# A change to a kernel

A Trainium2 kernel in raw Bass. Each change is traced through the code before it is run; then its result is given, and at the end why.

## The inputs

From the reference program:

~~~python
D_MODEL = 1024
BATCH = 1
SEQ = 512
DEPTH = 2
CHUNK = 64
HEAD_DIM = 64
ROPE_THETA = 10000.0
EPS = 1e-6
NEG = -1e30
SWA_WINDOW = 128
SWA_CHUNKS = SWA_WINDOW // CHUNK
SWA_Q_HEADS = 8
SWA_KV_HEADS = 2
SWA_GROUP = SWA_Q_HEADS // SWA_KV_HEADS
SWA_WIDTH = SWA_Q_HEADS * HEAD_DIM
SWA_KV_WIDTH = SWA_KV_HEADS * HEAD_DIM
SSM_WIDTH = 256
SSM_GROUP_CH = 16
SSM_GROUPS = SSM_WIDTH // SSM_GROUP_CH
SSM_STATE = 64
SSM_DT_MIN = 1e-3
SSM_DT_MAX = 1e-1
FOX_HEADS = 4
FOX_WIDTH = FOX_HEADS * HEAD_DIM
FOX_BLOCK = 128
MIX_WIDTH = SWA_WIDTH + SSM_WIDTH + FOX_WIDTH
D_FF = 2816
IN_SIZES = (SWA_WIDTH, SWA_KV_WIDTH, SWA_KV_WIDTH, SSM_WIDTH, FOX_WIDTH, FOX_WIDTH, FOX_WIDTH, FOX_HEADS)
IN_WIDTH = sum(IN_SIZES)
IN_SPLITS = tuple(int(s) for s in np.cumsum(IN_SIZES)[:-1])
MIX_SPLITS = (SWA_WIDTH, SWA_WIDTH + SSM_WIDTH)
kernel_name = "hymba_swa_s5_fox_macaron_trunk"
~~~

The reference program's inputs, by name, type and shape:

~~~text
x: float32 [1, 512, 1024]
norm_gains: float32 [2, 6, 1024]
ffn1_gate: float32 [2, 1024, 2816]
ffn1_up: float32 [2, 1024, 2816]
ffn1_down: float32 [2, 2816, 1024]
w_in: float32 [2, 1024, 1796]
swa_sinks: float32 [2, 8]
ssm_lambda_re: float32 [2, 16, 64]
ssm_lambda_im: float32 [2, 16, 64]
ssm_log_dt: float32 [2, 16]
ssm_b_re: float32 [2, 16, 64, 16]
ssm_b_im: float32 [2, 16, 64, 16]
ssm_c_re: float32 [2, 16, 16, 64]
ssm_c_im: float32 [2, 16, 16, 64]
ssm_d: float32 [2, 256]
ssm_glu_w: float32 [2, 256, 256]
ssm_glu_b: float32 [2, 256]
fox_f_bias: float32 [2, 4]
mix_norm_gain: float32 [2, 1024]
w_out: float32 [2, 1024, 1024]
ffn2_gate: float32 [2, 1024, 2816]
ffn2_up: float32 [2, 1024, 2816]
ffn2_down: float32 [2, 2816, 1024]
~~~

## The kernel

This version passes the check below. Parts that the changes do not touch are left out, as marked.

~~~python
from contextlib import ExitStack
import numpy as np
import concourse.bass as bass
from concourse import mybir
F32 = mybir.dt.float32
F32R = mybir.dt.float32r
BF16 = mybir.dt.bfloat16
I32 = mybir.dt.int32
ALU = mybir.AluOpType
ACT = mybir.ActivationFunctionType
AX = mybir.AxisListType
P = 128
SEQ = 512
D_MODEL = 1024
DEPTH = 2
N_MLOAD = 2
D_FF = 2816
KD = D_MODEL // P
KF = D_FF // P
KH = KF // 2
TOK = SEQ // P
HD = 64
SWA_HEADS, FOX_HEADS = 8, 4
SWA_PAIRS, FOX_PAIRS = SWA_HEADS // 2, FOX_HEADS // 2
QA0, KA0, VA0, US0, QC0, KC0, VC0, FC0, IN_W = 0, 512, 640, 768, 1024, 1280, 1536, 1792, 1796
STATES = 64
ST = 16 * STATES // P
EPS = 1e-6
NEG = -1e30
SCALE = HD ** -0.5
LAG_N, LAG_T, LAG_PV = 2, 3, 4
PROBS = 3
CL = 8
NCH = SEQ // CL
GROUPS = 16
# ... lines 36 to 45 stand in the diff
U_GU1 = 0
U_DOWN1 = U_GU1 + N_GU
U_IN = U_DOWN1 + N_DOWN
# ... lines 49 to 51 left out
U_LAYER = U_DOWN2 + N_DOWN
# ... lines 53 to 90 left out
def ahead(s, i):
    pi = s % 3
# ... lines 93 to 100 left out
def last_item(pr):
    return (pr + 1) * TOK if pr < SWA_PAIRS else SWA_PAIRS * TOK + (pr - SWA_PAIRS + 1) * 2 * TOK
K_ID, K_CAUSAL, K_SWA, K_COS, K_SIN = 0, 128, 256, 512, 1024
K_ALL = 1536
# ... lines 105 to 111 stand in the diff
    k = np.arange(P)[None, :]
    t[:, K_ID:K_ID + P] = np.eye(P, dtype=np.float32)
    t[:, K_CAUSAL:K_CAUSAL + P] = np.where(k <= q, 0.0, NEG)
    t[:, K_SWA:K_SWA + P] = np.where((q < 64) & (k >= 64), 0.0, NEG)
    t[:, K_SWA + P:K_SWA + 2 * P] = np.where((q < 64) & (k >= 64), NEG, 0.0)
    inv = (np.float32(10000.0) ** (-np.arange(0, HD, 2, dtype=np.float32) / np.float32(HD))).astype(np.float32)
    ang = np.arange(SEQ, dtype=np.float32)[:, None] * inv[None, :]
# ... lines 119 to 123 left out
def build(nc, x, norm_gains, ffn1_gate, ffn1_up, ffn1_down, w_in, swa_sinks, lam_re, lam_im, log_dt,
# ... lines 125 to 131 left out
    with ExitStack() as ctx:
        def sb(name, shape, dt=F32):
            return ctx.enter_context(nc.sbuf_tensor(name, shape, dt))
        def sem(name):
            return ctx.enter_context(nc.semaphore(name))
        hT = sb("hT", [P, KD, SEQ])
        xl = sb("xl", [P, KD, SEQ], F32R)
        with ExitStack() as alias:
            yF = alias.enter_context(nc.sbuf_tensor("yF", [P, KD, SEQ], F32))
        xh = sb("xh", [P, KD, SEQ], F32R)
        raw = sb("raw", [P, RAW_SLOTS, KH, P])
# ... lines 143 to 147 left out
        sig = sb("sig", [P, 2, SEQ])
        full = sb("full", [P, 2, SEQ])
# ... lines 150 to 152 left out
        prm = sb("prm", [P, R_A])
        ident = sb("ident", [P, P])
        identb = sb("identb", [P, P], BF16)
        maskb = sb("maskb", [P, K_COS - K_CAUSAL], BF16)
        ones = sb("ones", [P, P])
        eps_t = sb("eps_t", [P, 1])
        ln_t = sb("ln_t", [P, 1])
        sinks = sb("sinks", [P, DEPTH, SWA_HEADS])
        nsinks = sb("nsinks", [P, DEPTH, SWA_HEADS])
        fbias = sb("fbias", [P, DEPTH])
        ssm = sb("ssm", [P, 18, DEPTH * ST])
        dskT = sb("dskT", [P, GROUPS])
        rotc = sb("rotc", [P, 2, ST, NCH])
        dec = sb("dec", [P, ST, NCH])
        wk = sb("wk", [P, 5, ST])
        stat = sb("stat", [P, PROBS, 8])
# ... lines 169 to 174 stand in the diff
            at("hh_head", [P, H_FREE, SEQ])
            bbd = at("bbd", [P, 2, ST, CL, 16])
            prod = at("prod", [P, 2, ST, CL, 16])
# ... lines 178 to 201 left out
        with ExitStack() as alias:
            cmat = alias.enter_context(nc.sbuf_tensor("cmat", [P, 2, ST, P], F32))
# ... lines 204 to 223 left out
        ps = [ctx.enter_context(nc.psum_tensor(f"ps{b}", [P, SEQ], F32)) for b in range(8)]
        S_BANK, PT_BANK, PV_BANK, Y_BANK = (2, 3), 4, 0, (5, 7)
        SET_BANK = (4, 5)
        BU_BANK, POST_BANK, PRE_BANK = (6, 7), 6, 7
        DOWN = (4, 5)
        GLU_BANK = (5, 7)
        BRANCH = ((6, 0, 3, 4 * P), (5, 4, 5, 2 * P), (7, 6, 7, 2 * P))
# ... lines 231 to 233 left out
        unit_done = sem("unit_multiplied")
# ... lines 235 to 246 left out
        h_new = sem("residual_tile_ready")
# ... lines 248 to 256 left out
        x_hi = sem("input_tile_hi_ready")
        x_rdy = sem("input_tile_split_ready")
        dve_c = sem("vector_step")
        act_c = sem("scalar_step")
        pool_c = sem("pool_step")
# ... lines 262 to 268 stand in the diff
        s_set2 = sem("params_transposed")
        s_xt = sem("input_transposed")
        s_ssm = sem("ssm_scalars_ready")
        s_act0 = sem("ssm_function_done")
# ... lines 273 to 332 left out
        def w_high(slot, k0, k1):
            return wh[:, slot, k0:k1, :] if slot < SPLIT_SLOTS else (whx, whq, whr)[slot - SPLIT_SLOTS][:, k0:k1, :]
        def w_low(slot, k0, k1):
            return wl[:, slot, k0:k1, :] if slot < SPLIT_SLOTS else (wlx, wlq, wlr)[slot - SPLIT_SLOTS][:, k0:k1, :]
        def w_tile(high, slot, k):
# ... lines 338 to 356 stand in the diff
                sp.dma_start(dst, src).then_inc(landed[slot], 16)
# ... lines 358 to 364 stand in the diff
                with sp.Fori(0, KD // 2) as j:
                    for i in range(4):
                        rows = slice((i % 2) * KH * P, (i % 2 + 1) * KH * P)
                        load(l * U_LAYER + j * 4 + base_down + i, i, raw[:, i, :, :],
                             down[bass.ds(l, 1), rows, bass.ds(j * (2 * P) + (i // 2) * P, P)]
                             .rearrange("a (k p) f -> p (a k) f", p=P))
            def mixer_params(l):
                sp.wait_ge(y_used, l * (3 * KD) + KD + 2)
                sp.dma_start(view2(cosr[:, :, :]), const[:, K_COS:K_ALL]).then_inc(m_load, 16)
                sp.dma_start(gluw[:, :, :], glu_w[bass.ds(l, 1)].rearrange("a (k p) n -> p (a k) n", p=P)).then_inc(m_load, 16)
# ... lines 375 to 391 left out
            for t in range(TOK):
                sp.wait_ge(s_rowc, TOK + t + 1)
                sp.dma_start(out[0, t * P:(t + 1) * P, :],
                             yF[:, 2 * t:2 * t + 2, :].rearrange("p a n -> p (a n)")).then_inc(s_out, 16)
            sp.wait_ge(s_out, 16 * TOK)
# ... lines 397 to 415 stand in the diff
                return pe.matmul(bank, w_tile(False, slot, kw), xh[:, kx, :], start=False, stop=last)
            def unit_x(n, slot, bank, k0=0, nk=KD):
                pe.wait_ge(w_split, n + RAW_SLOTS + 1)
                for k in range(nk):
                    mm = three(bank, slot, k, k0 + k, k0 + k == 0, k0 + k == KD - 1)
# ... lines 421 to 429 stand in the diff
                            pe.wait_ge(w_split, cols[u][0] + RAW_SLOTS + 1)
                    for k in ks:
                        pe.wait_ge(x_hi, xn * KD + k + 1)
                        for u in us_:
                            bank = ps[u][:, :]
                            pe.matmul(bank, w_tile(True, cols[u][1], k), xh[:, k, :], start=(k == 0), stop=False)
                            pe.matmul(bank, w_tile(False, cols[u][1], k), xh[:, k, :], start=False, stop=False)
                        pe.wait_ge(x_rdy, xn * KD + k + 1)
                        for u in us_:
                            mm = pe.matmul(ps[u][:, :], w_tile(True, cols[u][1], k), xl[:, k, :], start=False, stop=(k == KD - 1))
                            if k == KD - 1:
                                mm.then_inc(unit_done, cols[u][2])
            def pre_norm(s):
                pe.wait_ge(sq_sum, (s + 1) * (KD - 1))
                pe.matmul(ps[PRE_BANK][:, :], ones[:, :], acc[:, :], start=True, stop=True).then_inc(pre_mm, 1)
# ... lines 445 to 454 left out
            def ssm_matrix(l, step):
                if step >= 2:
                    pe.wait_ge(z_ev, l * STEPS + step - 1)
                bank = ps[SET_BANK[step % 2]]
                if step == 0:
                    pe.wait_ge(z_bc, (l + 1) * (16 * 9))
                    for ri in range(2):
                        for T in range(2):
                            mm = pe.transpose(bank[:, (ri * 2 + T) * P:(ri * 2 + T + 1) * P], cnat[:, ri, T, :], ident[:, :])
                elif step <= 4:
                    pe.wait_ge(z_vd, l * 12 + 6)
                    ri, th = (step - 1) // 2, (step - 1) % 2
                    for t in range(4):
                        mm = pe.transpose(bank[:, t * P:(t + 1) * P],
                                          bbd[:, ri, th * 4 + t, :, :].rearrange("p i c -> p (i c)"), ident[:, :])
                else:
                    pe.wait_ge(z_ev, l * STEPS + step)
                    for t in range(ST):
                        for ri in range(2):
                            for h in range(2):
                                r = slice(64 * h, 64 * h + 64)
                                mm = pe.matmul(ps[SET_BANK[h]][:, t * 16:t * 16 + 16],
                                               bbd[r, ri, t, :, :].rearrange("p i c -> p (i c)"),
                                               cT[r, ri, t, :], start=(ri == 0), stop=(ri == 1), skip_group_check=True)
                                if t == ST - 1 and ri == 1 and h == 0:
                                    mm.then_inc(g_mm, 1)
                mm.then_inc(z_mm, 1)
            def ffn(l, base_gu, base_down, f_ffn, d_base):
                pi = 2 * f_ffn
                tiles = l * (2 * KF) + f_ffn * KF
# ... lines 485 to 490 stand in the diff
                    unit_x(n0 + u, gu_slot(u), ps[2 * gu_pair(u // 2) + u % 2][:, :])
                def four(j, step_of, first=False):
                    for i in range(4):
                        if i % 2 == 0:
                            pe.wait_ge(gu_free, tiles + 3 + i // 2 if first else j * 2 + (tiles + i // 2 + 1))
# ... lines 496 to 498 left out
                def steps(j):
# ... lines 500 to 508 left out
                def down_pair(j, peeled):
                    for i in range(4):
# ... lines 511 to 518 left out
                        for k in range(KH):
# ... lines 520 to 522 left out
                            mm = pe.matmul(bank, wl[:, slot, k, :], Hh[:, f, :], start=False, stop=(f == KF - 1))
# ... lines 524 to 528 left out
            def mixer(l):
# ... lines 530 to 540 left out
                def project_half(m, half):
# ... lines 542 to 546 left out
                    for k in range(half * (KD // 2), (half + 1) * (KD // 2)):
                        mm = three(ps[b][:, :], in_slot(u), k, k, k == 0, k == KD - 1)
                    if half:
                        mm.then_inc(unit_done, 1)
                def values(v):
# ... lines 552 to 554 left out
                    for t in range(TOK):
                        mm = pe.transpose(ps[PT_BANK][:, t * P:(t + 1) * P], vT[:, t * P:(t + 1) * P], ident[:, :])
                    mm.then_inc(vt_mm, 1)
                def ssm_in():
# ... lines 559 to 561 left out
                    for t in range(ST):
                        for h in range(2):
                            for ri in range(2):
                                mm = pe.matmul(ps[BU_BANK[ri]][64 * h:64 * h + 64, t * NCH:(t + 1) * NCH],
# ... lines 566 to 630 left out
                def attend(n):
# ... lines 632 to 640 left out
                    for a in (range(2) if kind == "swa" else [h % 2]):
                        for b, kt in enumerate(keys):
# ... lines 643 to 646 left out
                            mm = pe.matmul(ps[PV_BANK][64 * a:64 * a + 64, i * P:(i + 1) * P], v,
# ... lines 648 to 661 left out
                def glu():
                    pe.wait_ge(y_ld, (l + 1) * 16)
                    for m in range(2):
                        for k in range(2):
                            mm = pe.matmul(ps[GLU_BANK[m]][:, :], gluw[:, k, m * P:(m + 1) * P], us[:, k, :],
                                           start=(k == 0), stop=(k == 1))
                        mm.then_inc(gl_mm, 1)
                def out_part(d0, ks):
                    n = l * U_LAYER + U_OUT + d0
                    for k in ks:
# ... lines 672 to 679 left out
                        for d in (d0, d0 + 1):
                            mm = three(ps[out_bank(d)][:, :], out_slot(d), k, k, k == 0, k == KD - 1)
# ... lines 682 to 734 left out
            for half in range(2):
                pe.wait_ge(h_new, KD + DEPTH * 3 * KD - (4 if half == 0 else 0))
                for t in range(TOK):
                    for k in range(4):
                        mm = pe.transpose(ps[2 * t + half][:, k * P:(k + 1) * P],
                                          hT[:, 4 * half + k, t * P:(t + 1) * P], ident[:, :])
# ... lines 741 to 761 stand in the diff
                act.activation(w_high(slot, k0, nk), raw[:, slot4, 0:nk - k0, :], ACT.Copy).then_inc(w_hi, 1)
            def split_unit(n, slot, nk=KD, occupant=2, k0=0):
                split(n, n // 4, n % 4, slot, nk, occupant, k0)
            def split_ahead(s, i):
                n, slot, k0, k1, since = ahead(s, i)
                split_unit(n, slot, k1, since, k0)
            def root(total, width, r, lns, ln_count, done):
                act.activation(r, total, ACT.Ln, bias=eps_t[:, :], scale=1.0 / width).then_inc(lns, 1)
                act.wait_ge(lns, ln_count)
                act.activation(r, r, ACT.Exp, scale=-0.5).then_inc(done, 1)
            def post_norm(s):
                if s + 1 < 3 * DEPTH:
                    for i in third(s + 1):
                        split_ahead(s + 1, i)
                act.wait_ge(post_sum, s + 1)
                root(ps[POST_BANK][:, :], D_MODEL, rstd[:, :], ln_rdy, s * 2 + 2, post_r)
                if s + 1 < 3 * DEPTH:
# ... lines 779 to 792 stand in the diff
                split_ahead(s, fourth(s) + 2)
            def square_out(dn, last_unit, bank):
                act.wait_ge(unit_done, last_unit + SPLIT_SLOTS + 1)
                act.wait_ge(y_used, dn + 1)
                act.activation(sq[:, bank % 2, :], ps[bank][:, :], ACT.Square).then_inc(sq_rdy, 1)
            def ssm_matrix(l, step):
                act.wait_ge(z_mm, l * STEPS + step + 1)
                bank = ps[SET_BANK[step % 2]]
                if step == 0:
                    for ri in range(2):
                        for h in range(2):
                            r = slice(64 * h, 64 * h + 64)
                            src = bank[r, ri * 2 * P:(ri + 1) * 2 * P].rearrange("p (t g c) -> p t g c", g=2, c=16)
                            last = act.activation(cT[r, ri, :, :], src[:, :, h, :], ACT.Copy, scale=-1.0 if ri else 1.0)
                            last.then_inc(z_ev if ri and h else act_c, 1)
                elif step <= 4:
                    if step == 2:
                        act.wait_ge(z_zero, (l + 1) * 64)
                    if step >= 3:
                        act.wait_ge(z_st[step % 2], l * 32 + 16)
                    act.activation(evict[:, step % 2, :], bank[:, :], ACT.Copy).then_inc(z_ev, 1)
                else:
                    act.wait_ge(g_mm, l + 1)
                    for h in range(2):
                        act.activation(resp[:, :, :].rearrange("p (t h) c -> p t h c", h=2)[:, :, h, :],
                                       ps[SET_BANK[h]][:, 0:P].rearrange("p (t c) -> p t c", c=16),
                                       ACT.Copy).then_inc(z_ev if h else act_c, 1)
            def ffn(l, base_gu, base_down, f_ffn, d_base):
                def sigmoid(fn, between=None):
# ... lines 822 to 825 left out
                    act.activation(e, e, ACT.Exp, scale=-1.0).then_inc(si_a, 1)
                    act.wait_ge(si_a, fn * 4 + 2)
                    act.activation(e, e, ACT.Ln, bias=ones[:, 0:1]).then_inc(si_a, 1)
# ... lines 829 to 831 left out
                    act.activation(e, e, ACT.Exp).then_inc(si_a, 1)
                def high(fn, b, f_slice):
                    act.wait_ge(h_full, fn + 1)
                    act.activation(Hh[:, f_slice, :], full[:, b:b + 1, :], ACT.Copy).then_inc(h_hi, 1)
                tiles = l * (2 * KF) + f_ffn * KF
                n0 = l * U_LAYER + base_gu
                for f in range(4):
                    sigmoid(tiles + f, (lambda: split_unit(n0 + 6 + f, gu_slot(6 + f))) if f else None)
                    if f == 0:
                        act.wait_ge(unit_done, n0 + 3 + SPLIT_SLOTS + 1)
                        high(tiles, 0, bass.ds(0, 1))
                        split_unit(n0 + 6, gu_slot(6))
                    if f:
# ... lines 845 to 850 stand in the diff
                            sigmoid(f + tiles)
                        else:
# ... lines 853 to 860 stand in the diff
                if f_ffn == 0:
                    for j in range(3, SET_J):
                        four(j, steps(j), 0, l + 1 if j == SET_J - 1 else None)
                with act.Fori(3 if f_ffn else SET_J, KF // 2) as j:
                    four(j, {})
                fn = tiles + KF - 1
# ... lines 867 to 883 left out
            def mixer(l):
# ... lines 885 to 947 left out
                def square(d):
                    if d < 4:
                        src = qa[:, d, :]
                        act.wait_ge(o_free, l * N_PAIRS + d + 1)
                    elif d < 6:
                        src = yB[:, d - 4, :]
                        act.wait_ge(gl_v, l * 6 + d + 1)
                    else:
                        src = qf[:, 2 * (d - 6), :]
# ... lines 957 to 966 left out
                def branch_root(b):
                    bank, _, _, width = BRANCH[b]
# ... lines 969 to 976 left out
                for s in range(N_ITEMS + LAG_PV):
# ... lines 978 to 998 left out
                    if s - 1 in GELU_AT:
                        T = GELU_AT.index(s - 1)
# ... lines 1001 to 1019 left out
                n = l * U_LAYER + U_OUT
                for d in range(KD):
                    for i in SPLIT_BEHIND.get(d, ()):
                        split_unit(n + i, out_slot(i), KD, {4: 3, 5: 5}.get(i, 2))
                    if d == 7:
# ... lines 1025 to 1033 stand in the diff
                post_norm(l * 3)
                pre_norm(l * 3 + 1)
                mixer(l)
                post_norm(l * 3 + 1)
# ... lines 1038 to 1040 left out
            for half in range(2):
                for t in range(TOK):
                    act.wait_ge(s_row, half * TOK + t + 1)
                    if half == 0 and t == 0:
                        act.wait_ge(h_new, KD + DEPTH * 3 * KD)
                    act.activation(yF[:, 2 * t + half, :], ps[2 * t + half][:, :], ACT.Copy).then_inc(s_rowc, 1)
        @block.vector
        def _(dve):
            V = nc.vector
            steps = [0]
            def link(ins):
                steps[0] += 1
                ins.then_inc(dve_c, 1)
                dve.wait_ge(dve_c, steps[0])
            dve.sem_inc(w_split, RAW_SLOTS)
            dve.sem_inc(gu_free, 2)
            dve.sem_inc(y_used, 2)
            dve.sem_inc(proj_free[0], 1)
            dve.sem_inc(proj_free[1], 1)
# ... lines 1060 to 1117 stand in the diff
                                w_high(slot, k0, nk).bitcast(F32), ALU.subtract).then_inc(w_split, 1)
            def low_unit(n, slot, nk=KD, k0=0):
                low(n, n % 4, slot, nk, k0)
            def low_ahead(s, i):
                n, slot, k0, k1, _ = ahead(s, i)
                low_unit(n, slot, k1, k0)
            def x_low(s, d):
                l, pi = s // 3, s % 3
                dve.wait_ge(x_hi, (l * 4 + STAGE_X[pi]) * KD + d + 1)
                V.scalar_tensor_tensor(xl[:, d, :], hT[:, d, :], prm[:, bass.ds(l * 48 + STAGE_GAIN[pi] * KD + d, 1)],
                                       xh[:, d, :].bitcast(F32), ALU.mult, ALU.subtract).then_inc(x_rdy, 1)
            def pre_sum(s):
                for d in range(KD):
                    dve.wait_ge(psq, s * KD + d + 1)
                    if d == 1:
                        V.tensor_tensor(acc[:, :], sq[:, 0, :], sq[:, 1, :], ALU.add).then_inc(sq_sum, 1)
                    elif d:
                        dve.wait_ge(sq_sum, s * (KD - 1) + d - 1)
                        V.tensor_tensor(acc[:, :], acc[:, :], sq[:, d % 2, :], ALU.add).then_inc(sq_sum, 1)
# ... lines 1137 to 1167 left out
            def ffn(l, base_gu, base_down, f_ffn, d_base, post_gain):
# ... lines 1169 to 1190 left out
                tiles = l * (2 * KF) + f_ffn * KF
# ... lines 1192 to 1270 left out
            def mixer(l):
# ... lines 1272 to 1424 left out
                for s_ in range(N_ITEMS + LAG_N):
# ... lines 1426 to 1438 left out
                    if s_ in GELU_AT:
                        T = GELU_AT.index(s_)
# ... lines 1441 to 1446 left out
                    if s_ - 2 in GELU_AT:
                        T = GELU_AT.index(s_ - 2)
# ... lines 1449 to 1463 left out
                    if s_ in ADD_AT:
                        d = ADD_AT[s_]
                        dve.wait_ge(b_sq, l * KD + d + 1)
                        if d in (1, 5):
                            if d == 5:
                                dve.wait_ge(b_mm, l * 4 + 1)
                            V.tensor_tensor(acc[:, :], sq[:, 0, :], sq[:, 1, :], ALU.add).then_inc(b_add, 1)
                        else:
                            dve.wait_ge(b_add, l * 4 + d - 1)
                            V.tensor_tensor(acc[:, :], acc[:, :], sq[:, d % 2, :], ALU.add).then_inc(b_add, 1)
# ... lines 1474 to 1484 left out
                for d in range(KD - 1):
                    for i in SPLIT_BEHIND.get(d, ()):
                        low_unit(l * U_LAYER + U_OUT + i, out_slot(i))
                    out_tile(l, l * (3 * KD) + KD + d, yM[:, d, :], d, 1.0, out_bank(d), 3, d == 0)
# ... lines 1489 to 1498 stand in the diff
                mixer(l)
                post_norm(l * 3 + 1, lambda d: yM[:, d, :])
                ffn(l, U_GU2, U_DOWN2, 1, 2 * KD, 5)
                post_norm(l * 3 + 2, lambda d: yF[:, d, :])
        @block.gpsimd
        def _(pool):
            G = nc.gpsimd
            def await_(semaphore, value):
                pool.wait_ge(semaphore, value)
                pool.sem_inc(pool_gate, 1)
# ... lines 1509 to 1511 left out
            pool.dma_start(fbias[P - FOX_HEADS:P, :], fox_f_bias.rearrange("l h -> h l"),
                           allow_slow_non_contiguous=True).then_inc(s_small, 16)
            pool.dma_start(sinks[:, :, :].rearrange("p l h -> p (l h)"),
                           swa_sinks.rearrange("l h -> (l h)").unsqueeze(0).to_broadcast([P, DEPTH * SWA_HEADS]))\
                .then_inc(s_small, 16)
            n = [1]
            def settle(ins):
                n[0] += 1
                ins.then_inc(pool_c, 1)
                await_(pool_c, n[0])
# ... lines 1522 to 1529 left out
            def square_wk():
                G.tensor_tensor(wk[:, 2:4, :], wk[:, 0:2, :], wk[:, 0:2, :], ALU.mult)
                settle(G.tensor_tensor(wk[:, 4, :], wk[:, 0, :], wk[:, 1, :], ALU.mult))
                G.tensor_tensor(wk[:, 0, :], wk[:, 2, :], wk[:, 3, :], ALU.subtract)
                settle(G.tensor_tensor(wk[:, 1, :], wk[:, 4, :], wk[:, 4, :], ALU.add))
            def wk_wide(w):
                return [wk[:, i, :].unsqueeze(2).to_broadcast([P, ST, w]) for i in range(2)]
            def pair(t, sl):
# ... lines 1538 to 1547 stand in the diff
                        pool.dma_start(bnat[64 * g:64 * g + 64, ri, :, :],
                                       b[l].rearrange("(t g) s c -> g s t c", g=2)[g]).then_inc(z_bc, 16)
                        pool.dma_start(cnat[:, ri, :, 64 * g:64 * g + 64],
                                       c[l].rearrange("(T g) c s -> (g c) T s", T=2)).then_inc(z_bc, 16)
                pool.dma_start(dskT[P - 16:P, :], d_skip[l].rearrange("(g c) -> c g", c=16),
                               allow_slow_non_contiguous=True).then_inc(z_bc, 16)
                settle(G.memset(evict[:, 0, :], 0.0))
# ... lines 1555 to 1561 stand in the diff
                settle(G.tensor_tensor(wk[:, 1, :], ssm[:, MAG, lt], ssm[:, SN, lt], ALU.mult))
                G.memset(pw_b[:, 0, :, CL - 1:CL], 1.0)
                G.memset(pw_b[:, 1, :, CL - 1:CL], 0.0)
                for ri in range(2):
                    last = G.tensor_copy(pw_c[:, ri, :, 0:1], wk[:, ri, :].unsqueeze(2))
                settle(last)
# ... lines 1568 to 1572 left out
                await_(z_bc, (l + 1) * (16 * 9))
                z = [ssm[:, i, lt].unsqueeze(2).to_broadcast([P, ST, 16]) for i in (ZR, ZI)]
                times([bbar[:, ri, :, :] for ri in range(2)], [bnat[:, ri, :, :] for ri in range(2)], z, *scratch(16))
                pool.sem_inc(z_bb, 1)
# ... lines 1577 to 1611 left out
            for l in range(DEPTH):
# ... lines 1613 to 1637 left out
                pool.sem_inc(hs_rdy, 1)
                await_(o_mm, l + 1)
                await_(sy_mm, l + 1)
                G.memset(kf[HD:HD + 2, :, :], 1.0)
                settle(G.memset(qf[HD:HD + 2, :, :], 1.0))
                await_(cum_rdy, l + 1)
                for h in range(FOX_HEADS):
                    r = P - FOX_HEADS + h
                    pool.dma_start(qf[HD:HD + 1, h, :], full[r:r + 1, 0, :]).then_inc(aug_ld, 16)
                    pool.dma_start(kf[HD + 1:HD + 2, h, :], full[r:r + 1, 1, :]).then_inc(aug_ld, 16)
                await_(gl_v, l * 6 + 4)
# ... lines 1649 to 1651 left out
                await_(y_st, (l + 1) * (16 * CL))
                pool.dma_start(us[:, :, :], mix_y[l].rearrange("m p n -> p m n")).then_inc(y_ld, 16)
EXP_LN_SET = 6
# ... lines 1655 to 1660 stand in the diff
ADD_AT = {14: 1, 17: 2, 21: 3, 24: 5}
GELU_AT = (6, 9)
PROJECT_AT = {0: 9, 4: 10, 8: 11, 12: 12, 16: 13, 19: 14}
# ... lines 1664 to 1680 left out
    args.append(nc.dram_tensor("const", (P, K_ALL), F32, kind="ExternalInput").ap())
# ... lines 1682 to 1685 left out
~~~

## The check

Each version is built for the chip and then run in the instruction-level simulator with its race detector on. The run must end, and the outputs must be finite and agree with the reference within bounds. A version can fail by a data race, a semaphore race, a deadlock, NaN or inf, wrong values, a read of memory that it has not written, or a refusal by the build. The simulator fills memory that was never written with NaN and refuses most reads of bytes that still belong to an earlier tile.

## Change 1, to the kernel above

~~~diff
--- before.py
+++ after.py
@@ -36,10 +36,15 @@
 H_FREE = 13
 STEPS = 6
 STEP_UNIT = {12: 0, 18: 1, 19: 2, 20: 3, 21: 4, 23: 5}
-POWER_AT = 10
+POWER_AT = 12
 SET_J = 8
 FIRST = (((0,), (0, 1, 2)), ((1,), (0, 1, 2)), ((0, 1), (3,)), ((2,), (0, 1, 2, 3)), ((3,), (0, 1, 2, 3)),
          ((4,), (0, 1, 2, 3)), ((5,), (0, 1, 2, 3)), ((6, 7), (0,)), ((6, 7), (1,)), ((6, 7), (2,)), ((6, 7), (3,)))
+FIRST0 = (((0,), (0,)), ((0,), (1,)), ((1,), (0, 1)), ((0, 1), (2,)), ((2,), (0, 1, 2)), ((3,), (0, 1, 2)),
+          ((0, 1, 2, 3), (3,)), ((4,), (0, 1, 2, 3)), ((5,), (0, 1, 2, 3)),
+          ((6, 7), (0,)), ((6, 7), (1,)), ((6, 7), (2,)), ((6, 7), (3,)))
+X_TURN = {3: 4, 4: 5, 5: 6, 6: 7}
+P_TURN = 9
 GELU_C = float(np.sqrt(2.0 / np.pi))
 RAW_SLOTS, SPLIT_SLOTS = 4, 2
 N_GU, N_DOWN, N_IN, N_OUT = 2 * KF, 2 * KD, 16, KD
@@ -105,7 +110,7 @@
 R_GAIN, R_MIX, R_GLUB = 0, 96, 112
 R_A = 116
 R_LRE, R_LIM, R_LDT = 0, 16, 32
-R_B = 48
+R_B, R_C = 48, 68
 def constants():
     t = np.zeros((P, K_ALL), np.float32)
     q = np.arange(P)[:, None]
@@ -169,6 +174,12 @@
         with ExitStack() as inside:
             Hh = inside.enter_context(nc.sbuf_tensor("Hh", [P, KF, SEQ], F32R))
             Hl = inside.enter_context(nc.sbuf_tensor("Hl", [P, KF, SEQ], F32R))
+        with ExitStack() as alias:
+            alias.enter_context(nc.sbuf_tensor("par_head", [P, 8, SEQ], F32))
+            par = alias.enter_context(nc.sbuf_tensor("par", [P, 2, SEQ], F32))
+            maskf = alias.enter_context(nc.sbuf_tensor("maskf", [P, K_COS - K_CAUSAL], F32))
+            alias.enter_context(nc.sbuf_tensor("par_rest", [P, 12 * SEQ - (K_COS - K_CAUSAL)], F32))
+            xrow = alias.enter_context(nc.sbuf_tensor("xrow", [P, KD, SEQ], F32))
         with ExitStack() as setup:
             def at(name, shape):
                 return setup.enter_context(nc.sbuf_tensor(name, shape, F32))
@@ -262,7 +273,8 @@
         sp_gate = sem("sync_gate")
         pool_gate = sem("pool_gate")
         s_in = sem("params_landed")
-        s_in2 = sem("input_rows_landed")
+        s_in2 = [sem(f"input_half{i}_landed") for i in range(2)]
+        s_par = sem("late_params_landed")
         s_small = sem("sinks_and_bias_landed")
         s_set = sem("params_spread")
         prm_rdy = sem("params_in_columns")
@@ -338,19 +350,23 @@
             return (w_high if high else w_low)(slot, k, k + 1).rearrange("p a n -> p (a n)")
         @block.sync
         def _(sp):
-            sp.dma_start(yF[:, :, :].rearrange("p (t a) n -> p t (a n)", t=TOK),
-                         x[0].rearrange("(t p) d -> p t d", p=P)).then_inc(s_in2, 16)
+            x_rows = xrow[:, :, :].rearrange("p (t a) n -> p t a n", t=TOK)
+            def x_half(i):
+                sp.dma_start(x_rows[:, :, i, :],
+                             x[0].rearrange("(t p) d -> p t d", p=P)[:, :, i * SEQ:(i + 1) * SEQ]).then_inc(s_in2[i], 16)
+            x_half(0)
+            sp.dma_start(par[0:96, 0, 0:P], norm_gains.rearrange("l g (k p) -> (l g k) p", p=P)).then_inc(s_in, 16)
             sp.dma_start(ident[:, :], const[:, K_ID:K_ID + P]).then_inc(s_in, 16)
-            sp.dma_start(sig[0:96, 0, 0:P], norm_gains.rearrange("l g (k p) -> (l g k) p", p=P)).then_inc(s_in, 16)
-            sp.dma_start(sig[R_MIX:R_MIX + 16, 0, 0:P], mix_gain.rearrange("l (k p) -> (l k) p", p=P)).then_inc(s_in, 16)
-            sp.dma_start(sig[R_GLUB:R_GLUB + 4, 0, 0:P], glu_b.rearrange("l (k p) -> (l k) p", p=P)).then_inc(s_in, 16)
-            sp.dma_start(sig[R_LRE:R_LRE + 16, 1, 0:P],
-                         lam_re.rearrange("l (t g) s -> (l t) (g s)", g=2)).then_inc(s_in, 16)
-            sp.dma_start(sig[R_LIM:R_LIM + 16, 1, 0:P],
-                         lam_im.rearrange("l (t g) s -> (l t) (g s)", g=2)).then_inc(s_in, 16)
-            sp.dma_start(sig[R_LDT:R_LDT + 16, 1, P:P + 2],
-                         log_dt.rearrange("l (t g) -> (l t) g", g=2)).then_inc(s_in, 16)
-            sp.dma_start(full[:, 0, 0:K_COS - K_CAUSAL], const[:, K_CAUSAL:K_COS]).then_inc(s_in, 16)
+            def late_params():
+                sp.dma_start(par[R_LRE:R_LRE + 16, 1, 0:P],
+                             lam_re.rearrange("l (t g) s -> (l t) (g s)", g=2)).then_inc(s_par, 16)
+                sp.dma_start(par[R_LIM:R_LIM + 16, 1, 0:P],
+                             lam_im.rearrange("l (t g) s -> (l t) (g s)", g=2)).then_inc(s_par, 16)
+                sp.dma_start(par[R_LDT:R_LDT + 16, 1, P:P + 2],
+                             log_dt.rearrange("l (t g) -> (l t) g", g=2)).then_inc(s_par, 16)
+                sp.dma_start(par[R_B:R_B + 16, 1, 0:P], mix_gain.rearrange("l (k p) -> (l k) p", p=P)).then_inc(s_par, 16)
+                sp.dma_start(par[R_B + 16:R_C, 1, 0:P], glu_b.rearrange("l (k p) -> (l k) p", p=P)).then_inc(s_par, 16)
+                sp.dma_start(maskf[:, :], const[:, K_CAUSAL:K_COS]).then_inc(s_par, 16)
             def load(n, slot, dst, src):
                 sp.wait_ge(w_split, n + 1)
                 sp.sem_inc(sp_gate, 1)
@@ -358,7 +374,14 @@
             def columns(w, l, c0):
                 return w[bass.ds(l, 1), :, c0].rearrange("a (k p) f -> p (a k) f", p=P)
             def ffn_loads(l, base_gu, base_down, gate, up, down):
-                with sp.Fori(0, KF // 2) as j:
+                first = l == 0 and base_gu == U_GU1
+                if first:
+                    for i in range(4):
+                        if i == 2:
+                            x_half(1)
+                        load(i, i, raw[:, i, 0:KD, :], columns((gate, up)[i % 2], l, slice(i // 2 * P, i // 2 * P + P)))
+                    late_params()
+                with sp.Fori(1 if first else 0, KF // 2) as j:
                     for i in range(4):
                         load(l * U_LAYER + j * 4 + base_gu + i, i, raw[:, i, 0:KD, :],
                              columns((gate, up)[i % 2], l, bass.ds(j * (2 * P) + (i // 2) * P, P)))
@@ -397,19 +420,26 @@
         @block.tensor
         def _(pe):
             pe.sem_inc(unit_done, SPLIT_SLOTS)
-            pe.wait_ge(s_in, 16 * 8)
-            pe.wait_ge(s_in2, 16)
-            for k in range(KD):
-                if k == 7:
-                    pe.wait_ge(h_new, 1)
+            pe.wait_ge(dve_c, 1)
+            for _ in range(SPIN_START):
+                pe.matmul(ps[0][:, 0:P], ones[:, :], ones[:, :], start=True, stop=True, skip_group_check=True)
+            def turn_x(k):
+                if k >= 4:
+                    pe.wait_ge(s_in2[1], 16)
+                    pe.wait_ge(h_new, k - 3)
                 for t in range(TOK):
-                    mm = pe.transpose(ps[1 + k % 7][:, t * P:(t + 1) * P],
-                                      yF[:, 2 * t + k // 4, (k % 4) * P:(k % 4 + 1) * P], ident[:, :])
+                    mm = pe.transpose(ps[4 + k % 4][:, t * P:(t + 1) * P],
+                                      xrow[:, 2 * t + k // 4, (k % 4) * P:(k % 4 + 1) * P], ident[:, :])
                 mm.then_inc(s_xt, 1)
-                if k == 0:
-                    pe.wait_ge(s_set, 1)
-                    pe.transpose(ps[0][:, 0:R_A], sig[0:R_A, 0, 0:P], ident[0:R_A, 0:R_A]).then_inc(s_set2, 1)
-                    pe.transpose(ps[0][:, P:P + R_B], sig[0:R_B, 1, 0:P], ident[0:R_B, 0:R_B]).then_inc(s_set2, 1)
+            def turn_params():
+                pe.wait_ge(s_set, 1)
+                pe.wait_ge(h_new, 6)
+                pe.transpose(ps[5][:, 0:R_C], par[0:R_C, 1, 0:P], ident[0:R_C, 0:R_C]).then_inc(s_set2, 1)
+            pe.wait_ge(s_in, 16 * 2)
+            pe.transpose(ps[3][:, 0:96], par[0:96, 0, 0:P], ident[0:96, 0:96]).then_inc(s_set2, 1)
+            pe.wait_ge(s_in2[0], 16)
+            for k in range(4):
+                turn_x(k)
             def three(bank, slot, kw, kx, first, last):
                 pe.matmul(bank, w_tile(True, slot, kw), xh[:, kx, :], start=first, stop=False)
                 pe.matmul(bank, w_tile(True, slot, kw), xl[:, kx, :], start=False, stop=False)
@@ -421,9 +451,14 @@
                 mm.then_inc(unit_done, 1)
             def first_four(cols, xn, s):
                 seen = set()
-                for step, (ks, us_) in enumerate(FIRST):
-                    if step == len(FIRST) - 2:
+                order = FIRST if s else FIRST0
+                for step, (ks, us_) in enumerate(order):
+                    if step == len(order) - 2:
                         pre_norm(s)
+                    if s == 0 and step in X_TURN:
+                        turn_x(X_TURN[step])
+                    if s == 0 and step == P_TURN:
+                        turn_params()
                     for u in us_:
                         if u not in seen:
                             seen.add(u)
@@ -485,6 +520,8 @@
                 n0 = l * U_LAYER + base_gu
                 pe.wait_ge(gu_free, tiles + 2)
                 first_four([(n0 + i, gu_slot(i), 1) for i in range(4)], l * 4 + STAGE_X[pi], l * 3 + pi)
+                if tiles == 0:
+                    pe.wait_ge(prm_rdy, 2)
                 for u in range(4, 8):
                     if u == 6:
                         pe.wait_ge(pre_r, l * 3 + pi + 1)
@@ -741,21 +778,17 @@
                     mm.then_inc(s_row, 1)
         @block.scalar
         def _(act):
-            for k in range(KD):
-                act.wait_ge(s_xt, k + 1)
-                act.activation(hT[:, k, :], ps[1 + k % 7][:, :], ACT.Copy).then_inc(h_new, 1)
-            act.activation(maskb[:, :], full[:, 0, 0:K_COS - K_CAUSAL], ACT.Copy).then_inc(act_c, 1)
-            act.activation(identb[:, :], ident[:, :], ACT.Copy).then_inc(act_c, 1)
-            act.wait_ge(s_ssm, 1)
-            act.activation(ssm[:, 3, :], ssm[:, 2, :], ACT.Exp).then_inc(s_act0, 1)
-            act.wait_ge(s_ssm, 2)
-            act.activation(ssm[:, 4, :], ssm[:, 4, :], ACT.Exp).then_inc(s_act0, 1)
-            act.wait_ge(s_ssm, 3)
-            act.activation(ssm[:, 8, :], ssm[:, 7, :], ACT.Sin).then_inc(s_act0, 1)
-            act.activation(ssm[:, 9, :], ssm[:, 7, :], ACT.Sin, scale=0.5).then_inc(s_act0, 1)
-            act.add_instruction(mybir.InstLoadActFuncSet(name=nc.get_next_instruction_name(),
-                                                         act_func_set_id=EXP_LN_SET))
-            act.activation(ln_t[:, :], eps_t[:, :], ACT.Ln).then_inc(act_c, 1)
+            def ssm_functions():
+                act.wait_ge(s_ssm, 2)
+                act.activation(ssm[:, 4, :], ssm[:, 4, :], ACT.Exp).then_inc(s_act0, 1)
+                act.wait_ge(s_ssm, 3)
+                act.activation(ssm[:, 8, :], ssm[:, 7, :], ACT.Sin).then_inc(s_act0, 1)
+                act.activation(ssm[:, 9, :], ssm[:, 7, :], ACT.Sin, scale=0.5).then_inc(s_act0, 1)
+                act.add_instruction(mybir.InstLoadActFuncSet(name=nc.get_next_instruction_name(),
+                                                             act_func_set_id=EXP_LN_SET))
+                act.activation(ln_t[:, :], eps_t[:, :], ACT.Ln).then_inc(act_c, 1)
+                act.activation(maskb[:, :], maskf[:, :], ACT.Copy).then_inc(act_c, 1)
+                act.activation(identb[:, :], ident[:, :], ACT.Copy).then_inc(act_c, 1)
             def split(n, q, slot4, slot, nk, occupant=2, k0=0):
                 act.wait_ge(landed[slot4], q * 16 + 16)
                 act.wait_ge(unit_done, n + SPLIT_SLOTS + 1 - occupant)
@@ -779,14 +812,18 @@
                     split_ahead(s + 1, fourth(s + 1))
             def pre_norm(s):
                 l, pi = s // 3, s % 3
-                for d in range(KD):
+                for d in range(KD if s else 0):
                     act.wait_ge(h_new, s * KD + d + 1)
                     act.activation(xh[:, d, :], hT[:, d, :], ACT.Copy,
                                    scale=prm[:, bass.ds(l * 48 + STAGE_GAIN[pi] * KD + d, 1)]).then_inc(x_hi, 1)
                 for d in range(KD):
+                    if s == 0:
+                        act.wait_ge(h_new, d + 1)
                     if d >= 2:
                         act.wait_ge(sq_sum, s * (KD - 1) + max(1, d - 2))
                     act.activation(sq[:, d % 2, :], hT[:, d, :], ACT.Square).then_inc(psq, 1)
+                if s == 0:
+                    ssm_functions()
                 split_ahead(s, fourth(s) + 1)
                 act.wait_ge(pre_mm, s + 1)
                 root(ps[PRE_BANK][:, :], D_MODEL, rstd[:, :], ln_rdy, s * 2 + 1, pre_r)
@@ -845,6 +882,8 @@
                         high(tiles + f, f % 2, bass.ds(f, 1))
                 def four(j, step_of, i0=0, free=None):
                     for i in range(i0, 4):
+                        if i in step_of:
+                            ssm_matrix(l, step_of[i])
                         split(j * 4 + (n0 + i), j + n0 // 4, i, gu_slot(4 + i), KD)
                         f = j * 2 + (i // 2 - 1)
                         if i % 2 == 0:
@@ -853,8 +892,6 @@
                             if i == 1 and free is not None:
                                 act.wait_ge(z_done, free)
                             high(f + tiles, 1 - i // 2, bass.ds(f, 1))
-                        if i in step_of:
-                            ssm_matrix(l, step_of[i])
                 def steps(j):
                     return {u + 3 - 4 * j: step for u, step in STEP_UNIT.items()} if f_ffn == 0 else {}
                 four(2, steps(2), 2)
@@ -1025,9 +1062,18 @@
                         split_ahead(l * 3 + 2, 0)
                         split_ahead(l * 3 + 2, 1)
                     square_out(l * (3 * KD) + KD + d, n + d, out_bank(d))
+            def x_start(k):
+                act.wait_ge(s_xt, k + 1)
+                act.activation(xh[:, k, :], ps[4 + k % 4][:, :], ACT.Copy, scale=prm[:, k:k + 1]).then_inc(x_hi, 1)
+            split_ahead(0, 0)
             act.wait_ge(prm_rdy, 1)
-            for i in range(4):
-                split_ahead(0, i)
+            for k in range(KD):
+                x_start(k)
+                if k < 4:
+                    if k != 2:
+                        split_ahead(0, (1, 2, 0, 3)[k])
+            act.wait_ge(s_ssm, 1)
+            act.activation(ssm[:, 3, :], ssm[:, 2, :], ACT.Exp).then_inc(s_act0, 1)
             for l in range(DEPTH):
                 pre_norm(l * 3)
                 ffn(l, U_GU1, U_DOWN1, 0, 0)
@@ -1060,58 +1106,47 @@
             V.memset(ones[:, :], 1.0).then_inc(dve_c, 1)
             V.memset(eps_t[:, :], EPS).then_inc(dve_c, 1)
             steps[0] += 2
-            dve.wait_ge(s_in, 16 * 8)
-            link(V.tensor_copy(sig[R_LDT:R_LDT + 16, 1, 0:P].rearrange("p (g s) -> p g s", g=2),
-                               sig[R_LDT:R_LDT + 16, 1, P:P + 2].unsqueeze(2).to_broadcast([16, 2, STATES])))
-            dve.sem_inc(s_set, 1)
-            dve.wait_ge(s_set2, 2)
-            link(V.tensor_copy(prm[:, :], ps[0][:, 0:R_A]))
+            dve.wait_ge(s_set2, 1)
+            link(V.tensor_copy(prm[:, 0:96], ps[3][:, 0:96]))
             dve.sem_inc(prm_rdy, 1)
             (LR, LI, LDT, DT, MAG, TH, KK, RR, SN, SH, CS, ABR, ABI, T1, T2, DEN, ZR, ZI) = range(18)
             def s(i):
                 return ssm[:, i, :]
             def tt(o, a, b, op):
                 link(V.tensor_tensor(s(o), s(a), s(b), op))
-            link(V.tensor_scalar(s(LR), ps[0][:, P + R_LRE:P + R_LRE + 16], -1e-4, None, ALU.min))
-            link(V.tensor_copy(s(LI), ps[0][:, P + R_LIM:P + R_LIM + 16]))
-            link(V.tensor_copy(s(LDT), ps[0][:, P + R_LDT:P + R_LDT + 16]))
-            dve.sem_inc(s_ssm, 1)
-            dve.wait_ge(s_small, 32)
-            link(V.tensor_scalar(nsinks[:, :, :], sinks[:, :, :], -1.0, None, ALU.mult))
-            dve.wait_ge(s_act0, 1)
-            tt(MAG, LR, DT, ALU.mult)
-            dve.sem_inc(s_ssm, 1)
-            tt(TH, LI, DT, ALU.mult)
-            link(V.tensor_scalar(s(KK).bitcast(I32), s(TH), 1.0 / (2 * np.pi), None, ALU.mult))
-            link(V.tensor_copy(s(T1), s(KK).bitcast(I32)))
-            C1 = 6.28125
-            C2 = float(np.round((2 * np.pi - C1) * 2.0 ** 20) / 2.0 ** 20)
-            C3 = float(2 * np.pi - C1 - C2)
-            for c in (C1, C2, C3):
-                link(V.scalar_tensor_tensor(s(TH), s(T1), -c, s(TH), ALU.mult, ALU.add))
-            PI = float(np.nextafter(np.float32(np.pi), np.float32(0)))
-            link(V.tensor_scalar(s(RR), s(TH), PI, -PI, ALU.min, ALU.max))
-            dve.sem_inc(s_ssm, 1)
-            dve.wait_ge(s_act0, 4)
-            tt(T1, SH, SH, ALU.mult)
-            link(V.tensor_scalar(s(CS), s(T1), -2.0, 1.0, ALU.mult, ALU.add))
-            tt(ABR, MAG, CS, ALU.mult)
-            tt(ABI, MAG, SN, ALU.mult)
-            link(V.tensor_scalar(s(ABR), s(ABR), -1.0, None, ALU.add))
-            tt(T1, LR, LR, ALU.mult)
-            tt(T2, LI, LI, ALU.mult)
-            tt(DEN, T1, T2, ALU.add)
-            link(V.reciprocal(s(DEN), s(DEN)))
-            tt(T1, ABR, LR, ALU.mult)
-            tt(T2, ABI, LI, ALU.mult)
-            tt(T1, T1, T2, ALU.add)
-            tt(ZR, T1, DEN, ALU.mult)
-            tt(T1, ABI, LR, ALU.mult)
-            tt(T2, ABR, LI, ALU.mult)
-            tt(T1, T1, T2, ALU.subtract)
-            tt(ZI, T1, DEN, ALU.mult)
-            dve.sem_inc(s_ssm, 1)
-            setup = steps[0]
+            def spread():
+                dve.wait_ge(s_par, 16 * 6)
+                link(V.tensor_copy(par[R_LDT:R_LDT + 16, 1, 0:P].rearrange("p (g s) -> p g s", g=2),
+                                   par[R_LDT:R_LDT + 16, 1, P:P + 2].unsqueeze(2).to_broadcast([16, 2, STATES])))
+                dve.sem_inc(s_set, 1)
+            def ssm_scalars():
+                dve.wait_ge(s_set2, 2)
+                link(V.tensor_copy(s(LDT), ps[5][:, R_LDT:R_LDT + 16]))
+                dve.sem_inc(s_ssm, 1)
+                link(V.tensor_scalar(s(LR), ps[5][:, R_LRE:R_LRE + 16], -1e-4, None, ALU.min))
+                link(V.tensor_copy(s(LI), ps[5][:, R_LIM:R_LIM + 16]))
+                link(V.tensor_copy(prm[:, 96:R_A], ps[5][:, R_B:R_C]))
+                dve.sem_inc(prm_rdy, 1)
+                tt(T1, LR, LR, ALU.mult)
+                tt(T2, LI, LI, ALU.mult)
+                tt(DEN, T1, T2, ALU.add)
+                link(V.reciprocal(s(DEN), s(DEN)))
+                dve.wait_ge(s_small, 32)
+                link(V.tensor_scalar(nsinks[:, :, :], sinks[:, :, :], -1.0, None, ALU.mult))
+                dve.wait_ge(s_act0, 1)
+                tt(MAG, LR, DT, ALU.mult)
+                dve.sem_inc(s_ssm, 1)
+                tt(TH, LI, DT, ALU.mult)
+                link(V.tensor_scalar(s(KK).bitcast(I32), s(TH), 1.0 / (2 * np.pi), None, ALU.mult))
+                link(V.tensor_copy(s(T1), s(KK).bitcast(I32)))
+                C1 = 6.28125
+                C2 = float(np.round((2 * np.pi - C1) * 2.0 ** 20) / 2.0 ** 20)
+                C3 = float(2 * np.pi - C1 - C2)
+                for c in (C1, C2, C3):
+                    link(V.scalar_tensor_tensor(s(TH), s(T1), -c, s(TH), ALU.mult, ALU.add))
+                PI = float(np.nextafter(np.float32(np.pi), np.float32(0)))
+                link(V.tensor_scalar(s(RR), s(TH), PI, -PI, ALU.min, ALU.max))
+                dve.sem_inc(s_ssm, 1)
             def low(n, slot4, slot, nk, k0=0):
                 dve.wait_ge(w_hi, n + 1)
                 V.tensor_tensor(w_low(slot, k0, nk), raw[:, slot4, 0:nk - k0, :],
@@ -1489,10 +1524,20 @@
                 low_ahead(l * 3 + 2, 0)
                 low_ahead(l * 3 + 2, 1)
                 out_last(l, l * (3 * KD) + KD + 7, yM[:, 7, :], 7, 1.0, out_bank(7), 3)
-            for i in range(4):
-                low_ahead(0, i)
-            for d in range(KD):
-                x_low(0, d)
+            def x_start(k):
+                src = ps[4 + k % 4][:, :]
+                dve.wait_ge(x_hi, k + 1)
+                V.scalar_tensor_tensor(xl[:, k, :], src, prm[:, k:k + 1], xh[:, k, :].bitcast(F32),
+                                       ALU.mult, ALU.subtract).then_inc(x_rdy, 1)
+                V.tensor_copy(hT[:, k, :], src).then_inc(h_new, 1)
+            low_ahead(0, 0)
+            for k in range(KD):
+                x_start(k)
+                if k in (0, 1, 3):
+                    low_ahead(0, (1, 2, 0, 3)[k])
+                if k == 4:
+                    spread()
+            ssm_scalars()
             for l in range(DEPTH):
                 ffn(l, U_GU1, U_DOWN1, 0, 0, 1)
                 post_norm(l * 3, lambda d: yF[:, d, :])
@@ -1538,10 +1583,29 @@
                 return [t[:, ri, :, sl] for ri in range(2)]
             def scratch(w):
                 return [ptmp[:, i, 0:ST * w].rearrange("p (t w) -> p t w", w=w) for i in range(2)]
+            def ssm_products():
+                def s(i):
+                    return ssm[:, i, :]
+                def tt(o, a, b, op):
+                    settle(G.tensor_tensor(s(o), s(a), s(b), op))
+                await_(s_ssm, 3)
+                await_(s_act0, 4)
+                tt(T1, SH, SH, ALU.mult)
+                settle(G.tensor_scalar(s(CS), s(T1), -2.0, 1.0, ALU.mult, ALU.add))
+                tt(ABR, MAG, CS, ALU.mult)
+                tt(ABI, MAG, SN, ALU.mult)
+                settle(G.tensor_scalar(s(ABR), s(ABR), -1.0, None, ALU.add))
+                tt(T1, ABR, LR, ALU.mult)
+                tt(T2, ABI, LI, ALU.mult)
+                tt(T1, T1, T2, ALU.add)
+                tt(ZR, T1, DEN, ALU.mult)
+                tt(T1, ABI, LR, ALU.mult)
+                tt(T2, ABR, LI, ALU.mult)
+                tt(T1, T1, T2, ALU.subtract)
+                tt(ZI, T1, DEN, ALU.mult)
             def ssm_setup(l):
                 lt = slice(l * ST, (l + 1) * ST)
-                if l:
-                    await_(unit_done, l * U_LAYER + SPLIT_SLOTS)
+                await_(unit_done, l * U_LAYER + SPLIT_SLOTS + 1 - (1 if l else 0))
                 settle(G.memset(dskT[96:P, :], 0.0))
                 for ri, (b, c) in enumerate(((b_re, c_re), (b_im, c_im))):
                     for g in range(2):
@@ -1555,7 +1619,7 @@
                 for i in range(4):
                     pool.dma_start(ssm_t[l].rearrange("p g m -> p (g m)")[:, i * SEQ:(i + 1) * SEQ], evict[:, 0, :]).then_inc(z_zero, 16)
                 if l == 0:
-                    await_(s_ssm, 4)
+                    ssm_products()
                 else:
                     await_(pre_r, l * 3 + 1)
                 G.tensor_tensor(wk[:, 0, :], ssm[:, MAG, lt], ssm[:, CS, lt], ALU.mult)
@@ -1655,6 +1719,7 @@
 SPLIT_BEHIND = {0: (4, 5), 4: (6,), 5: (7,)}
 OUT_SPLIT_AT = {21: 0, 22: 1, 30: 2, 31: 3}
 OUT_AT = {26: (0,), 27: (1,), 28: (2,), 29: (3,), 31: (4,), 32: (5,)}
+SPIN_START = 12
 SPIN_HOLE, SPIN_AT = 18, {3: 12}
 SQUARE_AT = {12: 0, 13: 1, 16: 2, 20: 3, 22: 4, 23: 5, 28: 6}
 SUM_AT = {21: 0, 24: 1}
~~~

### Trace

1. Hunks in order.
- Constants: `POWER_AT` 10 to 12; `FIRST0`, `X_TURN`, `P_TURN`; `R_C` = 68.
- Buffers: a third alias over `Hh`/`Hl` with `par`, `maskf`, `xrow`. Semaphores: `s_in2` becomes a pair, `s_par` is new.
- Sync: x rows in halves to `xrow`; gains and `ident` on `s_in`; six late loads on `s_par`; the first four weight loads are peeled.
- Tensor: spin matmuls on bank 0; `turn_x` on banks 4-7; gains on bank 3; `turn_params` on bank 5; first units follow `FIRST0`; a wait `prm_rdy` 2.
- Scalar: setup becomes `ssm_functions` and `x_start`; `ssm_matrix` moves before `split`.
- Vector: `x_start`, `spread`, `ssm_scalars`.
- Pool: `ssm_products`, and a `unit_done` wait for layer 0. Last, `SPIN_START`.

2. Alias layout. `Hh` and `Hl` are 22 tiles of 512 floats each, 44 in all. The new alias uses 8 + 2 + 12 + 8 = 30: `par` is on Hh tiles 8-9, `maskf` is the first half of tile 10, and `xrow` is on tiles 22-29, which are Hl 0-7. It adds no space.

3. Are all rows of `par` written before PE reads them? `par[0:96, 0, 0:P]` takes 2*6*8 = 96 gain rows. In plane 1, rows 0-15, 16-31, 48-63 and 64-67 arrive by DMA. Rows 32-47 come from `spread`, which waits `s_par` 96; six loads of 16 give 96. `turn_params` reads `par[0:R_C, 1, 0:P]`, rows 0-67, after `s_set` 1. Full.
The gains transpose waits `s_in` 32, which is both loads in full. The Trainium skill says only the full DMA count shows that all data landed; every wait here asks for the full sum.

4. Sync queue: can it stall? `load` waits `w_split >= n + 1` with n = 0..3, and the vector engine starts `w_split` at 4. Half 1 of x and the late parameters therefore leave without compute. The Fori then starts at j = 1, unit 4. Its `l == 0` test needs `l` to be a Python integer; the Sync layer loop is left out.

5. Tensor prologue. Spin matmuls read `ones` after `dve_c` 1; the first vector increment is the memset of `ones`, and the second follows on the same FIFO. The bank 0 result is never read, and unit 0 starts with `start=(k == 0)`.
The gains go to bank 3, and the vector engine copies them before `prm_rdy` 1. Unit 3 first writes bank 3 at step 6, after `x_hi`, which the scalar engine raises only after `prm_rdy` 1. Ordered.

6. Bank reuse in `turn_x`. Bank `4 + k % 4`: k = 4 overwrites k = 0's bank after `h_new >= 1`, and k = 7 overwrites k = 3's after `h_new >= 4`. `h_new` rises when the vector engine has copied `hT`; that copy follows its `x_hi` wait, so the scalar read is over as well. Bank 5 for parameters waits `h_new` 6, so k = 5 has left. Bank 7 for `pre_norm(0)` waits `sq_sum` 7, which implies eight squares and `h_new` 8. Units 4 and up meet bank 5 only after `prm_rdy` 2, issued after all four reads of `ps[5]`. No pair of engines shares a bank unordered.

7. `FIRST0` by hand. Unit 0 takes k = 0 (step 0), 1 (2), 2 (4), 3 (5), 4, 5 (7, 8), 6-7 (9). Unit 2 takes 0, 1 (3), 2, 3, 4, 5, then 6-7 (11). Unit 3 takes 0-3 (6), 4, 5, then 6-7 (12). Each sees every k once, ascending, so start and stop flags hold and `unit_done` rises in unit order.

8. Is there a cycle among PE, scalar and vector? The scalar order is split 0, x0, split 1, x1, split 2, x2, x3, split 3, x4 to x7; vector lows match, since `(1, 2, 0, 3)[k]` gives 1, 2, 3 at k = 0, 1, 3. PE step 0 needs `w_split` 5 and x0; step 3 turns k = 4 after `h_new` 1; step 6 turns k = 7 after `h_new` 4, and its unit 3 needs low 3, which comes after x3. Step 7 needs x4, whose turn was step 3. Step 9 needs `spread` (after x4) and `h_new` 6, whose turns are done.
Then `ssm_scalars` needs `s_set2` 2 (step 9) and `s_act0` 1; scalar gives that after `s_ssm` 1, before `pre_norm(0)`. The squares at d = 2 need `pre_sum`, which comes after `ssm_scalars`, and that function waits for no later scalar step. Step 11 follows. No cycle.

9. Scalar reads in `ssm_functions`. `maskf` is read with no direct `s_par` wait, but `s_ssm` 3 follows `spread`'s wait on `s_par` in vector order. Hh tile 10 is later written by the scalar engine itself, after it has waited in `root` for its own later Ln (`ln_rdy`). `eps_t` and `ident` are ordered through the same chains. The Ln/Exp set is loaded after the two Sin calls, before `root`.

10. Pool: do its setup DMAs overwrite live `xrow` or `par`? It waits `unit_done` 0 + 2 + 1 = 3, the end of unit 0 at step 9. All turns and `turn_params` precede that matmul in PE order, and matmuls complete in program order per the Trainium skill. For l = 1 the value stays U_LAYER + 2. Earlier pool lines are left out.

11. `ssm_products`. After `s_ssm` 3 and `s_act0` 4 it reads LR, LI, DEN, MAG, SN, SH, all written by then; T1 is the vector engine's earlier scratch, finished before `s_ssm` 3. All operands are SBUF, legal for Pool, and each operation is settled, which meets the skill's warning that consecutive Pool instructions do not order the cores. The formulas match the removed ones. The names T1, SH, DEN and the rest must exist in the pool scope; the old code there used MAG, SN, CS, ZR, ZI, and the defining line is left out.

12. `prm[:, 96:R_A]` takes columns 48-67: 16 mix, then 4 glu, matching `R_MIX` 96 and `R_GLUB` 112.

13. Moved `ssm_matrix`. Scalar now waits `z_mm` before splitting unit u + 3 instead of after. For u = 12, j = 3 and i = 3, so unit 15 is held; units up to 14 are already split. Step 0 needs only `z_bc`, which Pool supplies after unit 0. For u = 18, unit 21 is held at j = 5, i = 1; PE's step needs `z_vd` 6 from the vector engine. The placement of that vector work, and the use of `POWER_AT`, are left out; printed lines show no return edge to unit 21's split.

14. Removed pieces: `s_ssm` 4 had one printed wait, replaced. `setup = steps[0]` has no printed reader. `act_c` still rises three times. `yF` is no longer written early.

15. Weighing. No printed fault is found. The riskiest new access is the parameter transpose into bank 5, between k = 5's reads and unit 5's matmul; `pe.wait_ge(h_new, 6)` closes the front and `pe.wait_ge(prm_rdy, 2)` the back. What remains unseen is the pool's names and the vector schedule around `POWER_AT`. The forecast is a pass.

Verdict before the run: it passes the check (chance of passing: 77 in 100).

### Result

The version passed the check.

## Why change 1 passed

A near version failed with a data race:

~~~text
RaceCondition: Single-core race (core 0)
WRITE(xh) without proper synchronization with prior op READ(yF) which is PE instruction #18, but this WRITE is only synchronized with PE instructions through #17.
Prior Instruction I-636 :  PE Matmult out=[dt.float32@ps5_set:[[512, 128], [1, 128]]] in=[dt.float32@ident_set:[[128, 128], [1, 128]], dt.float32@yF_set+128:[[4096, 128], [1, 128]]] start_tensor_calc=True stop_tensor_calc=True is_transpose=True tile_size=(128, 128) tile_position=(0, 0) 
[cut]
~~~

From that version to this one:

~~~diff
--- before.py
+++ after.py
@@ -179,4 +179,6 @@
             par = alias.enter_context(nc.sbuf_tensor("par", [P, 2, SEQ], F32))
             maskf = alias.enter_context(nc.sbuf_tensor("maskf", [P, K_COS - K_CAUSAL], F32))
+            alias.enter_context(nc.sbuf_tensor("par_rest", [P, 12 * SEQ - (K_COS - K_CAUSAL)], F32))
+            xrow = alias.enter_context(nc.sbuf_tensor("xrow", [P, KD, SEQ], F32))
         with ExitStack() as setup:
             def at(name, shape):
@@ -349,5 +351,5 @@
         @block.sync
         def _(sp):
-            x_rows = yF[:, :, :].rearrange("p (t a) n -> p t a n", t=TOK)
+            x_rows = xrow[:, :, :].rearrange("p (t a) n -> p t a n", t=TOK)
             def x_half(i):
                 sp.dma_start(x_rows[:, :, i, :],
@@ -425,13 +427,12 @@
                 if k >= 4:
                     pe.wait_ge(s_in2[1], 16)
-                    pe.wait_ge(x_hi, k - 3)
                     pe.wait_ge(h_new, k - 3)
-                    pe.wait_ge(x_rdy, k - 3)
                 for t in range(TOK):
                     mm = pe.transpose(ps[4 + k % 4][:, t * P:(t + 1) * P],
-                                      yF[:, 2 * t + k // 4, (k % 4) * P:(k % 4 + 1) * P], ident[:, :])
+                                      xrow[:, 2 * t + k // 4, (k % 4) * P:(k % 4 + 1) * P], ident[:, :])
                 mm.then_inc(s_xt, 1)
             def turn_params():
                 pe.wait_ge(s_set, 1)
+                pe.wait_ge(h_new, 6)
                 pe.transpose(ps[5][:, 0:R_C], par[0:R_C, 1, 0:P], ident[0:R_C, 0:R_C]).then_inc(s_set2, 1)
             pe.wait_ge(s_in, 16 * 2)
@@ -1526,9 +1527,8 @@
             def x_start(k):
                 src = ps[4 + k % 4][:, :]
-                dve.wait_ge(s_xt, k + 1)
-                V.tensor_copy(hT[:, k, :], src).then_inc(h_new, 1)
                 dve.wait_ge(x_hi, k + 1)
                 V.scalar_tensor_tensor(xl[:, k, :], src, prm[:, k:k + 1], xh[:, k, :].bitcast(F32),
                                        ALU.mult, ALU.subtract).then_inc(x_rdy, 1)
+                V.tensor_copy(hT[:, k, :], src).then_inc(h_new, 1)
             low_ahead(0, 0)
             for k in range(KD):
~~~

The place most easily broken is where the raw input rows lie while the scalar engine starts writing `xh`. `yF` is allocated inside a `with ExitStack() as alias` that closes before `xh = sb("xh", [P, KD, SEQ], F32R)`, so the two, equal in size, share bytes.

The near version put the rows in `yF`. The message names `ps5` and `yF_set+128`: turn k = 1, t = 0, reading tile 0, columns 128 to 255. Turns 0 to 3 all read tile 0, but the scalar `x_start(0)` writes `xh` tile 0 after `act.wait_ge(s_xt, k + 1)`, that is `s_xt` 1. With 12 spins, one gains transpose and four transposes for k = 0, that covers PE #17; the unprotected read is #18. The numbering fits, because the diff between the two versions leaves the count and order of these PE instructions unchanged.

Here `x_rows = xrow[...]` and `turn_x` reads `xrow`, which lies on `Hl` tiles 0 to 7, so `xh` writes touch no input row. In the passing kernel before the change, scalar setup waited through all eight `s_xt` before any later `xh` write. The rule, that a write needs an ordering with every earlier read of the bytes, comes from the message; the sharing comes from the code.

On a chip. No chip run of this version is shown, and a pass in the simulator leaves that open.

The trace in hindsight. The forecast was right, but the trace did not name the risk that broke the near version: step 14's "`yF` is no longer written early" notes the move without the `xh` sharing. Step 2 gives the placement of `xrow` on `Hl` that avoids it, and steps 6, 8 and 10 close the bank, cycle and Pool risks.

Step 2 is false in "`maskf` is the first half of tile 10": 512 - 128 = 384 of 512 floats, three quarters.

Steps 10, 11 and 13 rest partly on left-out lines: earlier Pool lines, the names in Pool's scope, and the vector work around `POWER_AT`. The pass settles these for the checker. The later writes of `Hl`, which no printed line shows, were not examined.

To carry over. When setup data moves into, or out of, a buffer that shares bytes with one written early, list every read of each tile and check that the first write waits for the last of them, not only for the first increment.
